# A change to a kernel

A Trainium2 kernel in Tile for eight cores. Each change is traced through the code before it is run; then its result is given, and at the end why.

## The inputs

From the reference program:

~~~python
D_MODEL = 1024
BATCH = 1
SEQ = 512
DEPTH = 2
CHUNK = 64
N_EVEN = (DEPTH + 1) // 2
N_ODD = DEPTH // 2
RMS_EPS = 1e-6
ROPE_THETA = 10000.0
DN_HEADS = 4
DN_DK = 128
DN_DV = 128
DN_CONV = 4
DN_QK = DN_HEADS * DN_DK
DN_V = DN_HEADS * DN_DV
DIFF_HEADS = 4
DIFF_HD = 64
DIFF_QK = DIFF_HEADS * 2 * DIFF_HD
DIFF_V = DIFF_HEADS * 2 * DIFF_HD
Q_BLOCK = 128
IN0_SPLITS = (3 * DN_QK if DN_QK == DN_V else 2 * DN_QK + DN_V, DN_HEADS, DN_HEADS, DN_V, DIFF_QK, DIFF_QK, DIFF_V)
IN0_WIDTH = sum(IN0_SPLITS)
MIX0_OUT = DN_V + DIFF_V
CA_HEADS = 16
CA_HD = D_MODEL // CA_HEADS
CA_LEFT_CHUNKS = 8
REL_CLIP = 256
D_FF = 2816
FFN_CONV = 3
kernel_name = "hybrid_deltanet_diffattn_chunkband_convffn"
_drawn_inputs = setup_float32
def setup_float32(seed: int = 0) -> dict:
    key = jax.random.key(0)
    ks = iter(jax.random.split(key, 40))
    def nrm(shape, scale):
        return jax.random.normal(next(ks), shape, jnp.float32) * scale
    def gain(shape):
        return 1.0 + nrm(shape, 0.02)
    dt = jnp.exp(jax.random.uniform(next(ks), (N_EVEN, DN_HEADS), jnp.float32, math.log(1e-3), math.log(1e-1)))
    return {
        "x": nrm((BATCH, SEQ, D_MODEL), 1.0),
        "even_norm_mix": gain((N_EVEN, D_MODEL)),
        "even_w_in": nrm((N_EVEN, D_MODEL, IN0_WIDTH), D_MODEL ** -0.5),
        "even_dn_conv": nrm((N_EVEN, DN_CONV, 2 * DN_QK + DN_V), DN_CONV ** -0.5),
        "even_dn_A_log": jnp.log(jax.random.uniform(next(ks), (N_EVEN, DN_HEADS), jnp.float32, 1.0, 16.0)),
        "even_dn_dt_bias": dt + jnp.log(-jnp.expm1(-dt)),
        "even_dn_norm": gain((N_EVEN, DN_DV)),
        "even_diff_lambda": nrm((N_EVEN, 4, DIFF_HD), 0.1),
        "even_diff_subln": gain((N_EVEN, 2 * DIFF_HD)),
        "even_w_out": nrm((N_EVEN, MIX0_OUT, D_MODEL), MIX0_OUT ** -0.5),
        "odd_norm_mix": gain((N_ODD, D_MODEL)),
        "odd_w_qkv": nrm((N_ODD, D_MODEL, 3 * CA_HEADS * CA_HD), D_MODEL ** -0.5),
        "odd_rel_bias": nrm((N_ODD, CA_HEADS, 2 * REL_CLIP + 1), 0.2),
        "odd_w_out": nrm((N_ODD, CA_HEADS * CA_HD, D_MODEL), (CA_HEADS * CA_HD) ** -0.5),
        "ffn_norm": gain((DEPTH, D_MODEL)),
        "ffn_w_in": nrm((DEPTH, D_MODEL, 2 * D_FF), D_MODEL ** -0.5),
        "ffn_conv_w": nrm((DEPTH, FFN_CONV, D_FF), FFN_CONV ** -0.5),
        "ffn_conv_b": nrm((DEPTH, D_FF), 0.01),
        "ffn_w_out": nrm((DEPTH, D_FF, D_MODEL), D_FF ** -0.5),
        "final_norm": gain((D_MODEL,)),
    }
def setup_float32(seed=0):
    import zlib
    import numpy as np
    out = dict(_drawn_inputs(seed))
    spreads = {}
    factors = {'even_dn_norm': 6.875,
     'even_diff_subln': 4.756,
     'odd_norm_mix': 8.0,
     'odd_rel_bias': 3.428,
     'ffn_norm': 3.089,
     'ffn_conv_b': 8.0,
     'final_norm': 2.828}
    for name, (base, spread) in spreads.items():
        noise = np.random.default_rng([zlib.crc32(name.encode()), seed]).standard_normal(out[name].shape)
        drawn = base * np.exp(spread * noise) if base else spread * noise
        out[name] = __import__('jax').numpy.asarray(drawn.astype(out[name].dtype))
    for name, factor in factors.items():
        out[name] = (out[name] * factor).astype(out[name].dtype)
    return out
def setup_inputs():
    return {k: jnp.asarray(v).astype(jnp.bfloat16) for k, v in setup_float32(0).items()}
~~~

## The kernel

This version passes the check below. Parts that the changes do not touch are left out, as marked.

~~~python
import contextlib
import math
import numpy as np
import ml_dtypes
import concourse.bass as bass
from concourse import mybir
ALLC = ("core_a", "core_b", "hbm")
F32 = mybir.dt.float32
BF = mybir.dt.bfloat16
HF = mybir.dt.float16
U16 = mybir.dt.uint16
I32 = mybir.dt.int32
AF = mybir.ActivationFunctionType
ALU = mybir.AluOpType
AX = mybir.AxisListType
EPS = 1e-6
NEG = -1.0e30
GROUPS = [list(range(8))]
NP = 4
T = 512 // NP
KC = (128, 128, 96)
LAM_INIT = 0.8 - 0.6 * math.exp(-0.3 * 0)
def input_shard_spec():
    return {
        "even_w_out": (None, None, ALLC),
        "odd_w_out": (None, None, ALLC),
        "odd_rel_bias": (None, ALLC, None),
        "odd_norm_mix": (None, ALLC),
        "ffn_norm": (None, ALLC),
        "final_norm": (ALLC,),
        "ffn_conv_w": (None, None, ALLC),
        "ffn_conv_b": (None, ALLC),
        "ffn_w_out": (None, ALLC, None),
    }
CB = {}
# ... lines 36 to 61 left out
def _rope():
    inv = 1.0 / (10000.0 ** (np.arange(0, 64, 2, dtype=np.float32) / 64.0))
    ang = inv[np.arange(128) % 32][:, None] * np.arange(512, dtype=np.float32)[None, :]
    return np.concatenate([np.cos(ang), np.sin(ang)], axis=1).astype(np.float16)
def kernel(tc, ins, outs):
    nc = tc.nc
    out = outs[0]
    cb_np = _consts()
    cdram = nc.inline_tensor(cb_np, name="kconsts")
    with (
        tc.sbuf_pool(name="sb", bufs=1) as sb,
        tc.sbuf_pool(name="wk", bufs=2) as wk,
        tc.psum_pool(name="pp", bufs=8) as pp,
        contextlib.ExitStack() as ctxs,
    ):
        _body(tc, nc, ins, out, cdram, cb_np.shape[1], sb, wk, pp, ctxs)
def _body(tc, nc, ins, out, cdram, CN, sb, wk, pp, ctxs):
    V, S, G, PE = nc.vector, nc.scalar, nc.gpsimd, nc.tensor
    ET = mybir.EngineType
    ctxs.enter_context(tc.manual_schedule(engines={ET.PE, ET.DVE, ET.Activation, ET.SP, ET.Pool}))
    z0cm = tc.sbuf_pool(name="z0", bufs=1)
    def ps(shape=(128, 512), dt=F32):
        return pp.tile(list(shape), dt, name="ps", tag="ps")
    SP = nc.sync
    W = T + 2
    DST = {}
    for p in range(NP):
        DST["oa", p] = sb.tile([128, 8, T], HF, name=f"agoa_{p}")
        DST["xa", p] = sb.tile([128, 8, W], U16, name=f"agxa_{p}")
    keys = list(DST)
    cc = [ctxs.enter_context(contextlib.ExitStack())]
    SEM = {}
    def open_block(ks):
        cc[0] = blocks.enter_context(tc.collective(replica_groups=GROUPS, shared_outs=[DST[k][:] for k in ks], sems=len(ks)))
        SEM.update({k: cc[0].sems[i] for i, k in enumerate(ks)})
# ... lines 97 to 99 left out
    cb = sb.tile([128, CN], BF, name="cb")
    S.dma_start(out=cb[:, 0:128], in_=cdram[:, 0:128])
    rowsA = z0.tile([8, 128], BF, name="rowsA")
    S.dma_start(out=rowsA[:], in_=ins["even_norm_mix"][0].rearrange("(a p) -> a p", p=128))
    def C(n, a=0, b=None):
        o, w = CB[n]
        return cb[:, o + a : o + (w if b is None else b)]
    x_sb = [z0.tile([128, 1024], BF, name=f"x{t}", tag=f"x{t}") for t in range(4)]
# ... lines 108 to 112 left out
    W0 = [z0.tile([128, 8, 128], BF, name=f"w0_{j}") for j in range(3)]
    def load_w0(j):
        SP.dma_start(out=W0[j][:], in_=wv0[:, :, bass.ds(woff + j * 512, 128)])
    h4 = pid % 4
    load_w0(1)
    wab = z0.tile([128, 8, 2], BF, name="wab")
    SP.dma_start(out=wab[:, :, 0:1], in_=wv0[:, :, bass.ds(h4 + 1536, 1)])
    SP.dma_start(out=wab[:, :, 1:2], in_=wv0[:, :, bass.ds(h4 + 1540, 1)])
    rowsB = z0.tile([14, 128], BF, name="rowsB")
# ... lines 122 to 125 left out
    alog = z0.tile([128, 2], BF, name="alog")
# ... lines 127 to 131 left out
    wg = z0.tile([128, 8, 128], BF, name="w0_g")
    SP.dma_start(out=wg[:], in_=wv0[:, :, bass.ds(h4 * 128 + 1544, 128)])
    cs = z0.tile([128, 1024], HF, name="cs")
    csd = nc.inline_tensor(_rope(), name="kcs")
    SP.dma_start(out=cs[:], in_=csd[:, :])
    lamt = z0.tile([128, 256], BF, name="lamt")
    SP.dma_start(out=lamt[:], in_=ins["even_diff_lambda"].rearrange("a b c -> a (b c)").to_broadcast([128, 256]))
    rowsC = sb.tile([4, 128], BF, name="rowsC")
# ... lines 140 to 142 left out
    rowsD = sb.tile([8, 352], BF, name="rowsD")
    SP.dma_start(out=rowsD[0:6, :], in_=ins["ffn_conv_w"].rearrange("l k c -> (l k) c"))
    SP.dma_start(out=rowsD[6:8, :], in_=ins["ffn_conv_b"][:, :])
    xo = sb.tile([128, 4, 128], BF, name="xo")
    SP.dma_start(out=xo[:], in_=ins["x"][0].rearrange("(t p) d -> p t d", p=128)[:, :, bass.ds(pid * 128, 128)])
    wo0 = sb.tile([128, 8, 128], BF, name="wo0")
    SP.dma_start(out=wo0[:], in_=ins["even_w_out"][0].rearrange("(kt p) c -> p kt c", p=128))
    WF, WD = [], []
    def load_ffn(l):
        w = sb.tile([128, 8, 2, 352], BF, name=f"wf{l}")
        src = ins["ffn_w_in"][l].rearrange("(kt p) c -> p kt c", p=128)
        for a in range(2):
            SP.dma_start(out=w[:, :, a, :], in_=src[:, :, bass.ds(pid * 352 + a * 2816, 352)])
        d = sb.tile([128, 3, 1024], BF, name=f"wd{l}")
        SP.dma_start(out=d[:, 0:2, :], in_=ins["ffn_w_out"][l][0:256].rearrange("(m p) c -> p m c", p=128))
        SP.dma_start(out=d[0:96, 2, :], in_=ins["ffn_w_out"][l][256:352])
        WF.append(w)
        WD.append(d)
# ... lines 161 to 163 left out
    for j in range(3):
        w = sb.tile([128, 8, 128], BF, name=f"w1_{j}")
        SP.dma_start(out=w[:], in_=wv1[:, :, bass.ds(pid * 128 + j * 1024, 128)])
        W1.append(w)
    scr = nc.dram_tensor("rbext", [2, 769], BF)
# ... lines 169 to 171 left out
    wo1 = sb.tile([128, 8, 128], BF, name="wo1")
    SP.dma_start(out=wo1[:], in_=ins["odd_w_out"][0].rearrange("(kt p) c -> p kt c", p=128))
    load_ffn(1)
    U = sb.tile([128, 2, 512], BF, name="U")
# ... lines 176 to 180 left out
    onec = sb.tile([128, 1], BF, name="onec")
    V.memset(onec[:], 1.0)
    onef = sb.tile([128, 1], F32, name="onef")
    V.memset(onef[:], 1.0)
    warm = sb.tile([128, 512], BF, name="warm")
    V.memset(warm[:], 0.0)
    def spin(n):
        p_ = ps()
        for _ in range(n):
            PE.matmul(p_[:], lhsT=warm[:, 0:128], rhs=warm[:], start=True, stop=True)
    lnz = sb.tile([128, 1], F32, name="lnz")
    S.activation(lnz[:], onef[:], AF.Exp)
    spin(3)
    idf = sb.tile([128, 128], F32, name="idf")
    V.tensor_copy(idf[:], ident)
    idh = sb.tile([128, 128], HF, name="idh")
    V.tensor_copy(idh[:], ident)
    mhalf = sb.tile([128, 4], F32, name="mhalf")
    G.memset(mhalf[:], -0.5)
    def rsq(v, n, scale, eps, name, addc=None, dt=F32):
        a = sb.tile([128, n], F32, name=name + "a")
        if addc is None:
            G.tensor_scalar(a[:], v, scale, eps, op0=ALU.mult, op1=ALU.add)
        else:
            G.tensor_scalar(a[:], v, scale, None, op0=ALU.mult)
            G.tensor_tensor(a[:], a[:], addc, op=ALU.add)
        r = sb.tile([128, n], dt, name=name)
        G.tensor_tensor(r[:], a[:], mhalf[:, 0:n], op=ALU.pow)
        return r
    def newton(v, n, scale, addc, name):
        a, y, t, r = (sb.tile([128, n], F32, name=name + q) for q in "aytr")
        V.scalar_tensor_tensor(a[:], v, scale, addc, op0=ALU.mult, op1=ALU.add)
        V.tensor_scalar(y[:].bitcast(I32), a[:].bitcast(I32), -0.5, float(0x5F3759DF), op0=ALU.mult, op1=ALU.add)
        for o in (y, r):
            V.tensor_tensor(t[:], y[:], y[:], op=ALU.mult)
            V.scalar_tensor_tensor(t[:], t[:], -0.5, a[:], op0=ALU.mult, op1=ALU.mult)
            V.scalar_tensor_tensor(o[:], t[:], 1.5, y[:], op0=ALU.add, op1=ALU.mult)
        return r
    def bcast(colt, n, o, eng=None):
        p_ = ps()
        for t in range(n):
            PE.matmul(p_[:, t * 128 : (t + 1) * 128], lhsT=colt[:, t : t + 1].to_broadcast([128, 128]), rhs=idf[:], start=True, stop=True)
        if eng is V:
            V.tensor_copy(o, p_[:, 0 : n * 128])
        else:
            S.activation(o, p_[:, 0 : n * 128], AF.Copy)
    prA = ps((128, 8), BF)
    PE.transpose(prA[:], rowsA[:], ident[0:8, 0:8])
    colA = sb.tile([128, 8], F32, name="colA")
    V.tensor_copy(colA[:], prA[:])
    ssq = z0.tile([128, 4], F32, name="ssq")
    junk = z0.tile([128, 1024], BF, name="junk")
    for t in range(2):
        S.activation(junk[:], x_sb[t][:], AF.Square, accum_out=ssq[:, t : t + 1])
    junk2 = z0.tile([128, 1024], BF, name="junk2")
    for t in (2, 3):
        V.scalar_tensor_tensor(junk2[:], x_sb[t][:], 1.0, x_sb[t][:], op0=ALU.mult, op1=ALU.mult, accum_out=ssq[:, t : t + 1])
    xT = [z0.tile([128, 512], HF, name=f"xT{k}") for k in range(8)]
# ... lines 239 to 251 left out
    rb0 = z0.tile([128, 512], F32, name="rb0")
    P0 = {}
    def proj_fm(j, p_=None, ks=range(8)):
        p_ = ps() if p_ is None else p_
        for k in ks:
            PE.matmul(p_[:], lhsT=W0[j][:, k, :], rhs=xT[k][:], start=(k == 0), stop=(k == 7))
        return p_
    def pre_evac(j, p_, f=1.0):
        pre = z0.tile([128, 516], HF, name=f"pre{j}")
        V.memset(pre[:, 0:4], 0.0)
        V.scalar_tensor_tensor(pre[:, 4:516], p_[:], f, rb0[:], op0=ALU.mult, op1=ALU.mult)
        P0[j] = pre
    colB = sb.tile([128, 14], F32, name="colB")
    def col_b():
        prB = ps((128, 14), BF)
        PE.transpose(prB[:], rowsB[:], ident[0:14, 0:14])
        V.tensor_copy(colB[:], prB[:])
    oT = [sb.tile([128, T], HF, name=f"oT{p}") for p in range(NP)]
# ... lines 270 to 273 left out
    def silu2(o, z, n=512):
        th = wk.tile([128, 512], HF, name="th", tag="th")
        S.activation(th[:, 0:n], z, AF.Tanh, scale=0.5)
        V.scalar_tensor_tensor(o, th[:, 0:n], 1.0, z, op0=ALU.add, op1=ALU.mult)
    col = sb.tile([128, 32], F32, name="col")
    def prep():
        prC = ps((128, 32), BF)
        PE.transpose(prC[:, 0:4], rowsC[:], ident[0:4, 0:4])
        for m, kc in enumerate(KC):
            PE.transpose(prC[0:kc, 4 + 8 * m : 12 + 8 * m], rowsD[:, m * 128 : m * 128 + kc], ident[0:8, 0:8])
        V.tensor_copy(col[:, 0:20], prC[:, 0:20])
        V.tensor_copy(col[0:96, 20:28], prC[0:96, 20:28])
    on_ = {}
    def tok_on(p, po, ro, gate):
        on_[p] = z0.tile([128, 128], HF, name=f"on{p}")
        if gate is None:
            S.activation(on_[p][:], po, AF.Copy, scale=ro)
        else:
            V.scalar_tensor_tensor(on_[p][:], po, ro, gate, op0=ALU.mult, op1=ALU.mult)
    def tok_t(p, gcol):
        pt = ps((128, T), HF)
        PE.transpose(pt[:], on_[p][:], idh[:])
        S.activation(oT[p][:], pt[:], AF.Copy, scale=gcol)
    def deltanet():
# ... lines 298 to 301 left out
        af = z0.tile([128, 2], F32, name="af")
        V.tensor_copy(af[:], alog[:])
        ea = z0.tile([128, 1], F32, name="ea")
        S.activation(ea[:], af[:, 0:1], AF.Exp)
        zz = z0.tile([128, 2, 4], F32, name="zz")
# ... lines 307 to 312 left out
        dg = z0.tile([128, 12, 128], BF, name="dg")
# ... lines 314 to 317 left out
        ez = z0.tile([128, 2, 4], F32, name="ez")
# ... lines 319 to 322 left out
        sp = z0.tile([128, 2, 4], F32, name="sp")
        V.scalar_tensor_tensor(sp[:], zz[:], 0.0, ez[:], op0=ALU.max, op1=ALU.add)
        g = z0.tile([128, 4], F32, name="g")
        V.tensor_scalar(g[:], sp[:, 0, :], ea[:], -1.0, op0=ALU.mult, op1=ALU.mult)
        gh = z0.tile([128, 2, 4], HF, name="gh")
        V.tensor_copy(gh[:, 0, :], g[:])
        V.tensor_tensor(gh[:, 1, :], g[:], gh[:, 0, :], op=ALU.subtract)
        beta = z0.tile([128, 4], F32, name="beta")
        S.activation(beta[:], sp[:, 1, :], AF.Exp, scale=-1.0)
        y = {}
        def conv(j, p_=None, taps=range(4)):
            pcv = ps() if p_ is None else p_
            for a in taps:
                PE.matmul(pcv[:], lhsT=dg[:, 4 * j + a, :], rhs=P0[j][:, 1 + a : 513 + a], start=(a == 0), stop=(a == 3))
            if 3 in taps:
                y[j] = z0.tile([128, 512], HF, name=f"y{j}")
            return pcv
# ... lines 340 to 350 left out
        ngc = z0.tile([128, 4], F32, name="ngc")
        V.tensor_scalar(ngc[:], pcol[:, 0:4], -1.0, None, op0=ALU.mult)
        sqk = wk.tile([128, 512], BF, name="sq", tag="sq")
        S.activation(sqk[:], y[1][:], AF.Square)
        DT = z0.tile([128, 4, 128], F32, name="DT", tag="x0")
# ... lines 356 to 370 left out
        cxp = z0.tile([128, 8], F32, name="cxp")
        S.activation(cxp[:], pcol[:], AF.Exp)
        kt = z0.tile([128, 4, 128], HF, name="kt")
        S.activation(kt[:], v4(pk[:]), AF.Copy)
        ssk = z0.tile([128, 4], F32, name="ssk")
        V.tensor_scalar(ssk[:], psk[:, 0:4], 4.0 * EPS, None, op0=ALU.add)
        sc = z0.tile([128, 4], F32, name="sc")
        V.reciprocal(sc[:], ssk[:])
        V.tensor_tensor(sc[:], sc[:], beta[:], op=ALU.mult)
        nsc = z0.tile([128, 4], F32, name="nsc")
        V.tensor_scalar(nsc[:], sc[:], -1.0, None, op0=ALU.mult)
        pv_ = proj_fm(2)
        NT = [z0.tile([128, 2, 128], HF, name=f"NT{h}") for h in range(2)]
        D4T = [z0.tile([128, 2, 128], HF, name=f"D4T{h}") for h in range(2)]
        D4, ImD, ImDT, Nn, L16, L64 = ([z0.tile([128, 2, 128], HF, name=f"{n}{h}") for h in range(2)] for n in ("D4", "ImD", "ImDT", "Nn", "L16", "L64"))
# ... lines 386 to 408 left out
        def mm2(dst, lhs, rhs, add=None):
            for tl in range(2):
                PE.matmul(dst[:, tl * 128 : (tl + 1) * 128], lhsT=tt(lhs, tl), rhs=tt(rhs, tl), start=True, stop=(add is None))
                if add is not None:
                    PE.matmul(dst[:, tl * 128 : (tl + 1) * 128], lhsT=idh[:], rhs=tt(add, tl), start=False, stop=True)
        def ev(name, h, src, eng):
            o = z0.tile([128, 2, 128], HF, name=f"{name}{h}", tag=f"{name.rstrip('01')}{h}")
            if eng is V:
                V.tensor_copy(o[:], v2(src))
            else:
                S.activation(o[:], v2(src), AF.Copy)
            return o
# ... lines 421 to 462 left out
        F = next(fill)
        kbg, kd, vb, qkT, qd, glb, gate, addc, sc0, late = F
        u, w, An, Qp = [], [], z0.tile([128, 8, 128], HF, name="An", tag="x1"), []
# ... lines 466 to 474 left out
        def anq(h):
# ... lines 476 to 485 left out
            q_ = z0.tile([128, 256], HF, name=f"Qp{h}")
# ... lines 487 to 489 left out
        ssn = z0.tile([128, 4], F32, name="ssn")
        og, ro = {}, {}
        def d_on(t):
            tok_on(t, og[t][:], ro[t][:], gate[:, t, :])
        def d_t(t):
            tok_t(t, colB[:, 12:13])
        for t in range(4):
            h, tl = divmod(t, 2)
            po = ps((128, 128))
            for cc in range(2):
                c, o = 2 * t + cc, cc * 64
                Sn = None
                if c < 7:
# ... lines 503 to 506 left out
                    Sn = z0.tile([128, 128], HF, name=f"S{c}")
# ... lines 508 to 522 left out
            sq_ = wk.tile([128, 128], BF, name="sqo", tag="sqo")
            S.activation(sq_[:], po[:], AF.Square, accum_out=ssn[:, t : t + 1])
            og[t] = z0.tile([128, 128], F32, name=f"og{t}")
# ... lines 526 to 537 left out
    def fillers(conv, y, sc, ssk, cxp, DT, gh, kt, pv_):
        kT = y[1]
        def halfs(j, pcv):
            th = wk.tile([128, 512], HF, name="th", tag="th")
            for i in range(2):
                sl = slice(i * 256, (i + 1) * 256)
                S.activation(th[:, sl], pcv[:, sl], AF.Tanh, scale=0.5)
                if i:
                    yield
                V.scalar_tensor_tensor(y[j][:, sl], th[:, sl], 1.0, pcv[:, sl], op0=ALU.add, op1=ALU.mult)
# ... lines 548 to 559 left out
        kbg = z0.tile([128, 4, 128], HF, name="kbg")
        kd = z0.tile([128, 4, 128], HF, name="kd")
        skd = z0.tile([128, 4], F32, name="skd")
# ... lines 563 to 583 left out
        qkT = z0.tile([128, 4, 128], HF, name="qkT")
        def qk_(t):
            V.scalar_tensor_tensor(qkT[:, t, :], pqk[:, t * 128 : (t + 1) * 128], sc[:, t : t + 1], DT[:, t, :], op0=ALU.mult, op1=ALU.mult)
# ... lines 587 to 591 left out
        vb = z0.tile([128, 4, 128], HF, name="vb")
        def vb_(t):
            S.activation(vb[:, t, :], pvt[:, t * 128 : (t + 1) * 128], AF.Copy, scale=rk[:, t : t + 1])
# ... lines 595 to 597 left out
        def gp(t, ks=range(8)):
            for k in ks:
                PE.matmul(pgt[:, t * 128 : (t + 1) * 128], lhsT=xT[k][:, t * 128 : (t + 1) * 128], rhs=wg[:, k, :], start=(k == 0), stop=(k == 7))
        r0h = z0.tile([128, 4], F32, name="r0h")
        G.tensor_scalar(r0h[:], r0[:], 0.5, None, op0=ALU.mult)
        sqq = wk.tile([128, 512], BF, name="sq", tag="sq")
# ... lines 604 to 609 left out
        glb = z0.tile([128, 8], F32, name="glb")
        S.activation(glb[:], pG[:].rearrange("p (c i) -> p c i", i=64)[:, :, 63], AF.Exp)
        eg = z0.tile([128, 512], HF, name="eg")
        S.activation(eg[:], pG[:], AF.Exp)
        qd = z0.tile([128, 512], HF, name="qd")
# ... lines 615 to 617 left out
        thg = z0.tile([128, 4, 128], HF, name="thg")
        gate = z0.tile([128, 4, 128], F32, name="gate", tag="x2")
        addc = z0.tile([128, 4], F32, name="addc")
# ... lines 621 to 624 left out
        def late(t, step):
            if t < 3:
                gp(t + 1, range(4 * step, 4 * step + 4))
            if step == 0:
                S.activation(thg[:, t, :], pgt[:, t * 128 : (t + 1) * 128], AF.Tanh, scale=r0h[:, t : t + 1])
            else:
                V.scalar_tensor_tensor(gate[:, t, :], thg[:, t, :], 1.0, pgt[:, t * 128 : (t + 1) * 128], op0=ALU.add, op1=ALU.mult)
        yield kbg, kd, vb, qkT, qd, glb, gate, addc, r0h, late
    def diff():
# ... lines 634 to 640 left out
        def rope(j):
            pr_ = ps()
            PE.matmul(pr_[:], lhsT=C("rot"), rhs=P0[j][:, 4:516], start=True, stop=True)
            a_ = wk.tile([128, 512], F32, name="ra", tag="ra")
            b_ = wk.tile([128, 512], F32, name="rb", tag="rb")
            G.tensor_tensor(a_[:], P0[j][:, 4:516], cs[:, 0:512], op=ALU.mult)
            V.tensor_tensor(b_[:], pr_[:], cs[:, 512:1024], op=ALU.mult)
            rp[j] = z0.tile([128, 512], HF, name=f"rope{j}")
            V.tensor_tensor(rp[j][:], a_[:], b_[:], op=ALU.add)
        rope(1)
        rope(0)
        vt = z0.tile([128, 4, 128], HF, name="vt")
        p_ = ps()
        for t in range(4):
            for k in range(8):
                PE.matmul(p_[:, t * 128 : (t + 1) * 128], lhsT=xT[k][:, t * 128 : (t + 1) * 128], rhs=W0[2][:, k, :], start=(k == 0), stop=(k == 7))
            S.activation(vt[:, t, :], p_[:, t * 128 : (t + 1) * 128], AF.Copy, scale=r0[:, t : t + 1])
        lp = z0.tile([128, 2, 64], F32, name="lp")
        lv = lamt[:].rearrange("p (a b c) -> p a b c", a=2, b=2)
        V.tensor_tensor(lp[:], lv[:, :, 0, :], lv[:, :, 1, :], op=ALU.mult)
        ls = z0.tile([128, 2], F32, name="ls")
        V.tensor_reduce(ls[:], lp[:], axis=AX.X, op=ALU.add)
        S.activation(ls[:], ls[:], AF.Exp)
        lam = z0.tile([128, 1], F32, name="lam")
        V.scalar_tensor_tensor(lam[:], ls[:, 0:1], LAM_INIT, ls[:, 1:2], op0=ALU.add, op1=ALU.subtract)
        nlam = z0.tile([128, 1], F32, name="nlam")
        V.tensor_scalar(nlam[:], lam[:], -1.0, None, op0=ALU.mult)
        sw = z0.tile([128, 1], F32, name="sw")
        V.tensor_scalar(sw[:], colB[:, 13:14], 1.0 - LAM_INIT, None, op0=ALU.mult)
        sm = z0.tile([128, 2, 4], F32, name="sm")
        ssn = z0.tile([128, 4], F32, name="ssn2")
        addc = z0.tile([128, 4], F32, name="addc2")
        PM, AA, AT_, OO = {}, {}, {}, {}
        def score(t):
            L = (t + 1) * 128
            for m in range(2):
                p_ = ps()
                PE.matmul(p_[:, 0:L], lhsT=rp[0][m * 64 : m * 64 + 64, t * 128 : L], rhs=rp[1][m * 64 : m * 64 + 64, 0:L], start=True, stop=False)
                PE.matmul(p_[:, L - 128 : L], lhsT=ident, rhs=C("amask"), start=False, stop=True)
                nm = wk.tile([128, 1], F32, name="nm", tag=f"nm{m}")
                V.reduce_max(nm[:], p_[:, 0:L], axis=AX.X, negate=True)
                P_ = wk.tile([128, 512], HF, name="P", tag=f"P{m}")
                S.activation(P_[:, 0:L], p_[:, 0:L], AF.Exp, bias=nm[:], accum_out=sm[:, m, t : t + 1])
                PM[t, m] = P_
        def comb(t):
            L = (t + 1) * 128
            c_ = wk.tile([128, 1], F32, name="c_", tag="c_")
            V.reciprocal(c_[:], sm[:, 1, t : t + 1])
            V.scalar_tensor_tensor(c_[:], c_[:], nlam[:], sm[:, 0, t : t + 1], op0=ALU.mult, op1=ALU.mult)
            A = wk.tile([128, 512], HF, name="A", tag="A")
            V.scalar_tensor_tensor(A[:, 0:L], PM[t, 1][:, 0:L], c_[:], PM[t, 0][:, 0:L], op0=ALU.mult, op1=ALU.add)
            AA[t] = A
            V.scalar_tensor_tensor(addc[:, t : t + 1], sm[:, 0, t : t + 1], EPS, sm[:, 0, t : t + 1], op0=ALU.mult, op1=ALU.mult)
        def trans(t):
            pt = ps((128, 512), HF)
            L = (t + 1) * 128
            for b in range(t + 1):
                PE.transpose(pt[:, b * 128 : (b + 1) * 128], AA[t][:, b * 128 : (b + 1) * 128], idh[:])
            AT_[t] = wk.tile([128, 512], HF, name="AT", tag="AT0")
            S.activation(AT_[t][:, 0:L], pt[:, 0:L], AF.Copy)
        def pv(t):
            po = ps((128, 128))
            for b in range(t + 1):
                PE.matmul(po[:], lhsT=AT_[t][:, b * 128 : (b + 1) * 128], rhs=vt[:, b, :], start=(b == 0), stop=(b == t))
            sq_ = wk.tile([128, 128], BF, name="sqo", tag="sqo")
            S.activation(sq_[:], po[:], AF.Square, accum_out=ssn[:, t : t + 1])
            OO[t] = z0.tile([128, 128], F32, name=f"oo{t}")
            V.tensor_copy(OO[t][:], po[:])
        for i in range(4 + 3):
            if i < 4:
                score(i)
            if 0 <= i - 1 < 4:
                comb(i - 1)
            if 0 <= i - 2 < 4:
                trans(i - 2)
            if 0 <= i - 3 < 4:
                t = i - 3
                pv(t)
                ro = rsq(ssn[:, t : t + 1], 1, 1.0 / 128, EPS, f"rof{t}", addc=addc[:, t : t + 1])
                tok_on(t, OO[t][:], ro[:], None)
                tok_t(t, sw[:])
    def act_table(f):
        S.activation(lnz[:], onef[:], f)
    with tc.If(pidc < 4) as cmp:
        deltanet()
    with cmp.Else():
        diff()
        prep()
        spin(26)
    z0cm.__exit__(None, None, None)
    z1 = ctxs.enter_context(tc.sbuf_pool(name="z1", bufs=1, reuse_waits="tile"))
    for nm_ in ("ob", "ra", "rb"):
        for p in range(NP):
            DST[nm_, p] = z1.tile([128, 8, T], HF, name=f"ag{nm_}_{p}")
    for nm_ in ("xb", "xc", "xd"):
        for p in range(NP):
            DST[nm_, p] = z1.tile([128, 8, W], U16, name=f"ag{nm_}_{p}")
    keys2 = [k for k in DST if k not in keys]
    gu = [[z1.tile([128, 516], HF, name=f"gu{l}_{m}") for m in range(3)] for l in range(2)]
    for l in range(2):
        for m in range(3):
            G.memset(gu[l][m][:, 0:4], 0.0)
    def gather(key, src):
        d = DST[key]
        inc = cc[0].remote_dma_broadcast_einops(d[:], src[:], remote_sem=SEM[key], repeat="R p f -> S p R f")
        cc[0].wait_inc(SEM[key], inc, acquire=[d[:]])
    def a2a(key, src):
        d = DST[key]
        inc = cc[0].remote_dma_broadcast_einops(d[:], src[:], remote_sem=SEM[key], rearrange="R p S f -> S p R f")
        cc[0].wait_inc(SEM[key], inc, acquire=[d[:]])
    for p in range(NP):
        gather(("oa", p), oT[p])
    DG = [sb.tile([128, 9, 128], BF, name=f"fdg{l}") for l in range(2)]
    hb = sb.tile([128, 32], F32, name="hb")
    def taps(l):
        for m, kc in enumerate(KC):
            yield [("xa", 2)] if l == 0 else [("act", 0, m)]
            if (l, m) == (0, 0):
                V.tensor_scalar(hb[:, 0:20], col[:, 0:20], 0.5, None, op0=ALU.mult)
                V.tensor_scalar(hb[0:96, 20:28], col[0:96, 20:28], 0.5, None, op0=ALU.mult)
                op("V", 0.15)
            for a in range(3):
                r_ = 4 + 8 * m + 3 * l + a
                V.tensor_scalar(DG[l][0:kc, 3 * m + a, :], ident[0:kc, :], col[0:kc, r_ : r_ + 1], None, op0=ALU.mult)
            due["taps", l] = op("V", 0.48) + HOP
    epsb = sb.tile([128, 1], F32, name="epsb")
    G.memset(epsb[:], EPS)
    xres = [None] * NP
    qk1 = z1.tile([128, 2, 512], HF, name="qk1")
    v1 = z1.tile([128, 4, 128], HF, name="v1")
    LAST = NP - 1
    HOP = 0.2
    free = dict.fromkeys("PVSGD", 0.0)
    due = {}
    def op(e, us, *after):
        free[e] = max([free[e]] + [t + HOP for t in after]) + us
        return free[e]
    banks = []
    ps_raw = ps
    def ps(*a):
        if len(banks) >= 8:
            free["P"] = max(free["P"], banks[-8] + HOP)
        banks.append(0.0)
        return ps_raw(*a)
    def copy_on(o, i, t, us, uv):
        if max(free["S"], t + HOP) + us <= max(free["V"], t + HOP) + uv:
            S.activation(o, i, AF.Copy)
            return op("S", us, t)
        V.tensor_copy(o, i)
        return op("V", uv, t)
    def sent(ev, t):
        t = op("G", 0.05, t)
        due[ev] = op("D", 0.74, t + 0.2) + 0.55
    def addx(p, lhs, key_in, key_out, gi, half):
        src = DST[key_in, p]
        yield [(key_in, p)]
        p_ = ps()
        for k in range(8):
            PE.matmul(p_[:, 0:T], lhsT=lhs(k), rhs=src[:, k, :], start=(k == 0), stop=(k == 7))
            if k == 0 and key_in == "oa":
                PE.matmul(p_[:, 0:T], lhsT=xo[:, p, :], rhs=ident, start=False, stop=False)
        t = op("P", 0.55)
        xn = z1.tile([128, T], F32, name=f"xr{key_out}_{p}", tag=f"xr{p}_{key_out in ('xb', 'xd')}")
        if key_in == "oa":
            V.tensor_copy(xn[:], p_[:, 0:T])
        else:
            V.scalar_tensor_tensor(xn[:], p_[:, 0:T], half, xres[p][:], op0=ALU.mult, op1=ALU.add)
        t = op("V", 0.2, t)
        xres[p] = xn
        sq = z1.tile([128, T], BF, name=f"sq{key_out}_{p}", tag=f"sq{p}")
        S.activation(sq[:], xn[:], AF.Square)
        due["sq", key_out, p] = op("S", 0.2, t) + HOP
        xg = z1.tile([128, W], U16, name=f"xg{key_out}_{p}", tag=f"xg{p}")
        S.activation(xg[:, 0:T].bitcast(HF), xn[:], AF.Copy, scale=col[:, gi : gi + 1])
        op("S", 0.2)
        yield [("sq", key_out, p)]
        p2 = ps((128, 8))
        PE.matmul(p2[:, 0:1], lhsT=sq[:], rhs=onec[:], start=True, stop=True)
        V.tensor_copy(xg[:, T:W].bitcast(F32), p2[:, 0:1])
        gather((key_out, p), xg)
        sent((key_out, p), op("V", 0.07, op("P", 0.03)))
    def msum(key, p):
        ms = z1.tile([128, 1], F32, name=f"ms{key}_{p}")
        V.tensor_reduce(ms[:], DST[key, p][:].bitcast(F32)[:, :, T // 2 : T // 2 + 1].rearrange("p r t -> p t r"), axis=AX.X, op=ALU.add)
        return ms
    R = {}
    def rms_r(key, p):
        yield [(key, p)]
        t = op("V", 0.08, due[key, p] - HOP)
        R[key, p] = rsq(msum(key, p)[:], 1, 1.0 / 1024, EPS, f"r{key}_{p}", dt=HF if key in ("xa", "xc") else F32)
        due["r", key, p] = op("G", 0.77, t) + HOP
    def rb_of(r, key, p):
        rb = z1.tile([128, T], F32, name=f"rb{key}_{p}", tag=f"rb{key == 'xb'}{p}")
        p_ = ps()
        fine = key == "xb"
        PE.matmul(p_[:, 0:T], lhsT=r[:].to_broadcast([128, 128]), rhs=idf[:] if fine else idh[:], start=True, stop=True)
        S.activation(rb[:], p_[:, 0:T], AF.Copy)
        return rb, op("S", 0.16, op("P", 0.26 if fine else 0.07))
    def ffn(l, p, key, out_key):
        xa = DST[key, p][:].bitcast(HF)
        c0 = 4 + p * T
        yield [("r", key, p)]
        rb, trb = rb_of(R[key, p], key, p)
        act, q_, tq = {}, {}, {}
        def proj(m, a):
            kc = KC[m]
            p_ = ps()
            for k in range(8):
                PE.matmul(p_[0:kc, 0:T], lhsT=WF[l][:, k, a, m * 128 : m * 128 + kc], rhs=xa[:, k, 0:T], start=(k == 0), stop=(k == 7))
            t = op("P", 0.53)
            if a == 0:
                V.tensor_tensor(gu[l][m][0:kc, c0 : c0 + T], p_[0:kc, 0:T], rb[0:kc, :], op=ALU.mult)
                due["g", l, p] = op("V", 0.2, t, trb) + HOP
            else:
                act[m] = z1.tile([128, T], HF, name=f"act{l}_{p}_{m}", tag=f"act{p % 2}_{m}")
                V.tensor_tensor(act[m][0:kc, :], p_[0:kc, 0:T], q_[m][0:kc, :], op=ALU.mult)
                due["act", l, p] = op("V", 0.2, t) + HOP
        def conv(m):
            kc = KC[m]
            c_ = ps()
            for a in range(3):
                PE.matmul(c_[0:kc, 0:T], lhsT=DG[l][0:kc, 3 * m + a, 0:kc], rhs=gu[l][m][0:kc, c0 - 2 + a : c0 - 2 + a + T], start=(a == 0), stop=(a == 2))
            t = op("P", 0.2)
            bi = slice(10 + 8 * m + l, 11 + 8 * m + l)
            th = z1.tile([128, T], HF, name=f"th{l}_{p}_{m}", tag=f"th{p % 2}_{m}")
            S.activation(th[0:kc, :], c_[0:kc, 0:T], AF.Tanh, scale=0.5, bias=hb[0:kc, bi])
            t = op("S", 0.25, t)
            q_[m] = z1.tile([128, T], F32, name=f"q{l}_{p}_{m}", tag=f"q{p % 2}_{m}")
            V.scalar_tensor_tensor(q_[m][0:kc, :], c_[0:kc, 0:T], col[0:kc, bi], rb[0:kc, :], op0=ALU.add, op1=ALU.mult)
            op("V", 0.26, t)
            tq[m] = th
        def gate(m):
            kc = KC[m]
            V.scalar_tensor_tensor(q_[m][0:kc, :], tq[m][0:kc, :], 1.0, q_[m][0:kc, :], op0=ALU.add, op1=ALU.mult)
            op("V", 0.2)
        proj(0, 0)
        yield []
        proj(1, 0)
        yield []
        proj(2, 0)
        yield [("taps", l)] + ([("g", l, p - 1)] if p else [])
        conv(0)
        conv(1)
        gate(0)
        proj(0, 1)
        yield [("g", l, p)]
        conv(2)
        gate(1)
        proj(1, 1)
        yield []
        gate(2)
        proj(2, 1)
        yield [("act", l, p), "blk"]
        last = (l, p) == (1, LAST)
        if last:
            act_table(AF.Sqrt)
        sg = z1.tile([128, 8, T], HF, name=f"sg{l}_{p}", tag=f"sg{p}")
        for q in range(2):
            po = ps()
            for d in range(4 * q, 4 * q + 4):
                for m in range(3):
                    kc = KC[m]
                    PE.matmul(po[:, (d % 4) * T : (d % 4 + 1) * T], lhsT=WD[l][0:kc, m, d * 128 : (d + 1) * 128], rhs=act[m][0:kc, :], start=(m == 0), stop=(m == 2))
            t = op("P", 0.8)
            t = copy_on(sg[:, 4 * q : 4 * q + 4, :], po[:].rearrange("p (a t) -> p a t", a=4), t, 0.48, 0.6)
            if q == 0:
                t0_ = t
                yield []
        a2a((out_key, p), sg)
        sent((out_key, p), max(t, t0_))
    def qkv(p):
        xa = DST["xb", p][:].bitcast(HF)
        yield [("r", "xb", p)]
        r = R["xb", p]
        rb, trb = rb_of(r, "xb", p)
        for j in range(2):
            p_ = ps()
            for k in range(8):
                PE.matmul(p_[:, 0:T], lhsT=W1[j][:, k, :], rhs=xa[:, k, 0:T], start=(k == 0), stop=(k == 7))
            due["k", p] = op("V", 0.2, op("P", 0.53), trb) + HOP
            V.scalar_tensor_tensor(qk1[:, j, p * T : (p + 1) * T], p_[:, 0:T], 0.125 if j == 0 else 1.0, rb[:], op0=ALU.mult, op1=ALU.mult)
            yield []
        pv = ps()
        for k in range(8):
            PE.matmul(pv[:, 0:128], lhsT=xa[:, k, 0:T], rhs=W1[2][:, k, :], start=(k == 0), stop=(k == 7))
        due["v", p] = op("S", 0.25, op("P", 0.53)) + HOP
        S.activation(v1[:, p, :], pv[:, 0:128], AF.Copy, scale=r[:, 0:1])
    o1 = [z1.tile([128, T], HF, name=f"o1_{p}") for p in range(NP)]
    def attn(t_, h):
        L = (t_ + 1) * 128
        hs = slice(h * 64, h * 64 + 64)
        yield [("k", q) for q in range(t_ + 1)]
        p_ = ps()
        PE.matmul(p_[:, 0:L], lhsT=C("flip"), rhs=U[:, h, 512 - L : 512], start=True, stop=False)
        PE.matmul(p_[:, L - 128 : L], lhsT=ident, rhs=C("amask"), start=False, stop=False)
        PE.matmul(p_[:, 0:L], lhsT=qk1[hs, 0, t_ * 128 : L], rhs=qk1[hs, 1, 0:L], start=False, stop=True)
        t = op("V", 0.07 + L * 1.04e-3, op("P", 0.07 + L * 1.24e-3))
        due["ex", t_, h] = op("S", 0.25 + L * 0.8e-3, t) + HOP
        nm = z1.tile([128, 1], F32, name=f"nm{t_}_{h}")
        V.reduce_max(nm[:], p_[:, 0:L], axis=AX.X, negate=True)
        P_ = z1.tile([128, 512], HF, name=f"P{t_}_{h}", tag=f"P{t_ % 2}{h}")
        sm = z1.tile([128, 1], F32, name=f"sm{t_}_{h}")
        S.activation(P_[:, 0:L], p_[:, 0:L], AF.Exp, bias=nm[:], accum_out=sm[:])
        yield [("ex", t_, h)]
        V.reciprocal(sm[:], sm[:])
        V.tensor_scalar(P_[:, 0:L], P_[:, 0:L], sm[:], None, op0=ALU.mult)
        op("V", 0.07)
        due["sc", t_, h] = op("V", 0.13 + L * 0.27e-3, free["V"]) + HOP
        yield [("sc", t_, h)]
        pt = ps((128, 512), HF)
        for b in range(t_ + 1):
            PE.transpose(pt[:, b * 128 : (b + 1) * 128], P_[:, b * 128 : (b + 1) * 128], idh[:])
        t = op("P", 0.066 * (t_ + 1))
        A_ = z1.tile([128, 512], HF, name=f"AT{t_}_{h}", tag=f"AT{t_ % 2}{h}")
        due["at", t_, h] = copy_on(A_[:, 0:L], pt[:, 0:L], t, 0.06 + L * 0.83e-3, 0.07 + L * 0.52e-3) + HOP
        yield [("at", t_, h)] + [("v", q) for q in range(t_ + 1)]
        po = ps((128, 128))
        for b in range(t_ + 1):
            PE.matmul(po[hs, :], lhsT=v1[:, b, hs], rhs=A_[:, b * 128 : (b + 1) * 128], start=(b == 0), stop=(b == t_))
        due["o1", t_, h] = t = copy_on(o1[t_][hs, :], po[hs, :], op("P", 0.066 * (t_ + 1)), 0.16, 0.2)
        if ("o1", t_, 1 - h) in due:
            gather(("ob", t_), o1[t_])
            sent(("ob", t_), t)
    def final(p):
        xa = DST["xd", p][:].bitcast(HF)
        yield [("r" if p < LAST else "sq", "xd", p)]
        if p < LAST:
            r = R["xd", p]
        else:
            yield [("xd", p)]
        P_ = []
        for q in range(2):
            p_ = ps((128, 512), HF)
            for k in range(4):
                PE.transpose(p_[:, k * 128 : (k + 1) * 128], xa[:, 4 * q + k, 0:T], idh[:])
            t = op("P", 0.27)
            P_.append(p_)
        if p == LAST:
            ms = msum("xd", p)
            sr = z1.tile([128, 1], F32, name="sr")
            S.activation(sr[:], ms[:], AF.Sqrt, scale=1.0 / 1024, bias=epsb[:])
            r = z1.tile([128, 1], F32, name="rf")
            V.reciprocal(r[:], sr[:])
        op("V", 0.39, t)
        op("S", 0.57, t)
        for q in range(2):
            ob = z1.tile([128, 512], BF, name=f"ob{p}_{q}", tag=f"ob{p % 2}{q}")
            if q == 0:
                V.tensor_scalar(ob[:], P_[q][:], r[:], None, op0=ALU.mult)
                nc.sync.dma_start(out=out[0, p * T : (p + 1) * T, 0:512], in_=ob[:])
            else:
                S.activation(ob[:], P_[q][:], AF.Copy, scale=r[:])
                S.dma_start(out=out[0, p * T : (p + 1) * T, 512:1024], in_=ob[:])
    def second_block():
        yield [("xa", p) for p in range(NP)]
        blocks.close()
        open_block(keys2)
        due["blk"] = 0.0
    PRIO = dict.fromkeys(("xa", "xb", "xc", "xd"), (-1, -1, -1, -1))
    PRIO["blk"], PRIO["taps"] = (-2,), (-1, -1)
    for k, f in (("O0", 0), ("R0", 0), ("O1", 0), ("R1", 0), ("Q", 4), ("A", 8), ("F0", 20), ("F1", 30), ("E", 40)):
        PRIO[k] = tuple(f + p for p in range(NP))
    wo = lambda w: lambda k: w[:, k, :]
    eye = lambda k: idh[:]
    tasks = []
    def add(kind, p, g):
        tasks.append([PRIO[kind][p], len(tasks), g, next(g)])
    for l in range(2):
        add("taps", l, taps(l))
    for p in range(NP):
        due["oa", p] = (0.3, 0.3, 0.6, 3.2)[p]
        add("O0", p, addx(p, wo(wo0), "oa", "xa", 0, None))
        add("F0", p, ffn(0, p, "xa", "ra"))
        add("R0", p, addx(p, eye, "ra", "xb", 2, 0.5))
        add("Q", p, qkv(p))
        add("A", p, attn(p, 0))
        add("A", p, attn(p, 1))
        add("O1", p, addx(p, wo(wo1), "ob", "xc", 1, 1.0))
        add("F1", p, ffn(1, p, "xc", "rb"))
        add("R1", p, addx(p, eye, "rb", "xd", 3, 0.5))
        add("E", p, final(p))
        for k in ("xa", "xb", "xc", "xd")[: 4 - (p == LAST)]:
            add(k, p, rms_r(k, p))
    add("blk", 0, second_block())
    while tasks:
        able = [(max([due[e] for e in t[3] if t[0] > -2], default=0.0), t) for t in tasks if all(e in due for e in t[3])]
        ready = [x for x in able if x[0] <= free["P"] + 0.05]
        if ready:
            t = min(ready, key=lambda x: x[1][:2])[1]
        else:
            when, t = min(able, key=lambda x: (x[0], x[1][:2]))
            gap = when - free["P"]
            if gap > 0.6:
                spin(min(int((gap - 0.3) / 0.3), 8))
            free["P"] = when
        was, nb = dict(free), len(banks)
        try:
            t[3] = next(t[2])
        except StopIteration:
            tasks.remove(t)
        for j in range(nb, len(banks)):
            banks[j] = max([free[e] for e in "PVS" if free[e] > was[e]], default=0.0)
~~~

## The check

Each version is built for the chip and then run in the instruction-level simulator with its race detector on. The run must end, and the outputs must be finite and agree with the reference within bounds. A version can fail by a data race, a semaphore race, a deadlock, NaN or inf, wrong values, a read of memory that it has not written, or a refusal by the build. The simulator fills memory that was never written with NaN and refuses most reads of bytes that still belong to an earlier tile. Tile gives a tile its slot at its first write; tiles of one tag take their slots in the order in which the code first writes them, while other ready work may be reordered; a deadlock over slots is found when the kernel is built.

## Change 1, to the kernel above

~~~diff
--- before.py
+++ after.py
@@ -998,8 +998,17 @@
         due["blk"] = 0.0
     PRIO = dict.fromkeys(("xa", "xb", "xc", "xd"), (-1, -1, -1, -1))
     PRIO["blk"], PRIO["taps"] = (-2,), (-1, -1)
-    for k, f in (("O0", 0), ("R0", 0), ("O1", 0), ("R1", 0), ("Q", 4), ("A", 8), ("F0", 20), ("F1", 30), ("E", 40)):
-        PRIO[k] = tuple(f + p for p in range(NP))
+    PRIO.update(
+        O0=(7, 12, 14, 11),
+        F0=(18, 21, 25, 29),
+        R0=(3, 4, 5, 17),
+        Q=(28, 26, 24, 23),
+        A=(19, 13, 16, 20),
+        O1=(2, 9, 22, 0),
+        F1=(33, 34, 31, 35),
+        R1=(10, 6, 8, 1),
+        E=(30, 32, 27, 15),
+    )
     wo = lambda w: lambda k: w[:, k, :]
     eye = lambda k: idh[:]
     tasks = []
~~~

### Trace

1. The diff has one hunk. The loop that gave each kind `f + p` is replaced by `PRIO.update(...)` with 36 hand-set numbers for `O0, F0, R0, Q, A, O1, F1, R1, E`. The entries for `xa..xd`, `blk` and `taps` stay. No shape, tag, semaphore or index changes. The numbers decide the order in which the `while tasks` loop emits instructions, and so the order of reads and writes on `qk1`, `gu`, the `p % 2` tags and the PSUM ring.

2. Legality and coverage. Each tuple has `NP` = 4 entries, so `PRIO[kind][p]` is in range. `t[0] > -2` is still false only for `blk`. No operand is new, so no space or engine rule is touched. All cores run the same loop with the same model times, so the exchanges keep one common order.

3. What orders two tasks? A task may run when all its keys are in `due`; among those with time <= `free["P"] + 0.05`, the smallest priority runs. A key therefore protects data by itself only if it is set no earlier than the step that emits the last write it stands for. Two keys are set early:
 - `due["k", p]` is set inside `for j in range(2)`, before `qk1[:, 1, ...]` is written by j = 1.
 - `due["g", l, p]` is set by each `proj(m, 0)`; after `proj(0, 0)` it exists although `gu[l][1]` and `gu[l][2]` of block p are unwritten.
 Before the change Q (4..7) beat A (8..11) and `F1` rose with p, which covered both gaps. Now `A=(19,13,16,20)` beats `Q=(28,26,24,23)`, and `F1` of p = 2 (31) beats p = 1 (34).

4. Start of the model, by hand. O0(0) runs at 0.3 and O0(1) next. The xa keys become 4.36, 5.10, 5.84 and 7.15. `blk` opens as soon as all four are in `due`. F0(0) starts at 5.61, interleaved with F0(1), and ends near 13.65. F0(1) ends near 18.19, and F0(2) ends at 23.72. F0 priorities still rise with p, and at each F0 conv the preceding block has already run `proj(2, 0)`: F0(0) at 7.27 before F0(1)'s conv at 11.12, F0(1) at 11.12 before F0(2)'s conv at 18.75, F0(2) at 18.75 before F0(3)'s conv at 26.63. The first FFN layer keeps its halo.

5. Does attention slip between the two halves of `qkv`?
 - Q0: j = 0 ends at P = 25.57 with `k,0` = 26.17. Attention is not ready, so j = 1 runs and ends at 26.10.
 - Q1: j = 0 ends near 28.43 with `k,1` about 29.52. The short R0(2) sum and the P scaling come first, and then j = 1 at 28.46.
 - Q2: j = 0 ends at 34.36 with `k,2` = 34.8. Attention 1 inserts 0.13 of transposes, reaching 34.49, still early for 34.8. j = 1 follows.
 - Q3: j = 0 ends at 49.69 with `k,3` about 50.34; only the rms task enters, which takes no PE time. j = 1 follows.
 In this estimate that gap is not hit, though the margin for Q2 is about 0.3.

6. Tag `P{t_ % 2}{h}`: attention 0 finishes its last transposes by about 31.36, and attention 2 first writes near 36. The order is clean. Attention 1 likewise ends near 36 before attention 3 near 50.8.

7. The second FFN. `ob0` arrives at 35.33 and gives `r,xc,0` = 41.67. F1(0) starts at 41.69; its three `a = 0` projections end by 43.9, and its convolutions and `a = 1` projections by 46.67. Then it waits for `act,1,0` = 47.27. In that wait F1(1), whose `r,xc,1` = 45.02, is the ready task: it emits `proj(0, 0)`, ending at P = 47.30, with `due["g",1,1]` = 47.9. It yields `[]` at priority 34.

8. Who runs next? F1(0) at 33 is ready and emits both halves of its down projection, to P = 48.9. Q3 has `r,xb,3` about 48.95, inside the 0.05 window. It takes three steps at priority 23, to about 50.75. Then `attn(3, 0)` and `attn(3, 1)` at 20 take the PE to about 52. R1(0) at 10 follows, `rb,0` having arrived near 51.5. Through most of this F1(1) at 34 stays behind.

9. Meanwhile `xc2` arrives at 49.08 and `r,xc,2` comes due about 51.39. So after 52 both F1(2) at 31 and F1(1) at 34 are ready, and F1(2) wins. Its `proj(0,0)`, `proj(1,0)` and `proj(2,0)` are separated by `yield []`, which is ready at once. Its next wait is `yield [("taps", l)] + ([("g", l, p - 1)] if p else [])`: taps came due near 22, and `("g",1,1)` has been in `due` since step 7. It passes.

10. What does F1(2) then read? `conv(1)` uses `gu[l][m][0:kc, c0 - 2 + a : c0 - 2 + a + T]` with c0 = 4 + 2*128 = 260. For a = 0 that is columns 258..385. Block 1 owns columns 132..259, so 258 and 259 belong to F1(1). In `gu[1][1]` they are written only by F1(1)'s `proj(1, 0)`, which in this estimate has likely not been emitted. The projections of the other blocks write their own columns, and `G.memset(gu[l][m][:, 0:4], 0.0)` covers columns 0..3.

11. Can dependency tracking repair this? The read is emitted before the write, and PE and Vector are under `manual_schedule` with both engines listed. The later write becomes a write after a read; nothing makes the matmul wait for it. The `z1` pool also follows the closed `z0` pool, so the bytes are either never written or hold earlier data.

12. How sensitive is step 8? If the borderline 48.95 missed its window, F1(1) would get one slot and write `proj(1, 0)`. Then `proj(2, 0)` could still trail, and F1(2)'s `conv(2)`, gated by its own `("g",1,2)`, would then read columns 258 and 259 of `gu[1][2]` unwritten. F1(1) needs two slots before F1(2) becomes ready, while higher-priority Q3 and attention 3 fill most of that span. Whether the fault hangs on one rounding is not settled by these sums.

13. Remaining place: F1(2) shares `act0_m`, `th0_m` and `q0_m` with F1(0), which emitted its last reads by 48.9. That reuse is ordered.

14. Forecast. The new order lets F1(2)'s convolution read the two halo columns of block 1 before their writer is emitted. That is a read of unwritten bytes, met before any wrong output could be compared. NaN in the result is the next way it could show. The times are hand sums, so a shift that spares it remains possible.

Verdict before the run: it reads memory that it has not written, or goes out of bounds (chance of passing: 12 in 100).

### Result

The version read memory that it had not written, or went out of bounds.

~~~text
concourse.bass_interp.WorkerFailure: Worker process crashed during simulation: 1 (exit code 1), 2 (exit code 1), 3 (exit code 1), 4 (exit code 1), 5 (exit code 1), 6 (exit code 1), 7 (exit code 1), 8 (exit code 1)
Worker 1 raised RuntimeError: Attempt to read data for sbuf tensor qk1_1389 (id: 295) accessed memory that's potentially conflicting with
- Y10_733 (line 415, id: 141)
- M2T10_737 (line 415, id: 142)
~~~

## Trying a fix

The message says a read of `qk1` met bytes still marked as those of `Y10` and `M2T10`, likely `z0` tiles from `ev`. So part of `qk1` was read before its first write. Step 3 names the gap, and step 5 wrongly clears it. `qkv` sets `due["k", p]` in the pass j = 0, before `qk1[:, 1, ...]` is written. With Vector idle the key lies 0.6 past PE, so one `addx` sum of 0.55 between the halves brings it into the 0.05 window. `A=(19,13,16,20)` then beats `Q=(28,26,24,23)`, and `attn` reads `qk1[hs, 1, 0:L]`. The repair must publish each key only with its last write; this keeps all 36 priorities. The same slip stands at `due["g", l, p]`, which step 10 exploits, and at `due["taps", l]`.

~~~diff
--- before.py
+++ after.py
@@ -763,5 +763,7 @@
                 r_ = 4 + 8 * m + 3 * l + a
                 V.tensor_scalar(DG[l][0:kc, 3 * m + a, :], ident[0:kc, :], col[0:kc, r_ : r_ + 1], None, op0=ALU.mult)
-            due["taps", l] = op("V", 0.48) + HOP
+            t = op("V", 0.48) + HOP
+            if m == 2:
+                due["taps", l] = t
     epsb = sb.tile([128, 1], F32, name="epsb")
     G.memset(epsb[:], EPS)
@@ -851,5 +853,7 @@
             if a == 0:
                 V.tensor_tensor(gu[l][m][0:kc, c0 : c0 + T], p_[0:kc, 0:T], rb[0:kc, :], op=ALU.mult)
-                due["g", l, p] = op("V", 0.2, t, trb) + HOP
+                t = op("V", 0.2, t, trb) + HOP
+                if m == 2:
+                    due["g", l, p] = t
             else:
                 act[m] = z1.tile([128, T], HF, name=f"act{l}_{p}_{m}", tag=f"act{p % 2}_{m}")
@@ -918,5 +922,7 @@
             for k in range(8):
                 PE.matmul(p_[:, 0:T], lhsT=W1[j][:, k, :], rhs=xa[:, k, 0:T], start=(k == 0), stop=(k == 7))
-            due["k", p] = op("V", 0.2, op("P", 0.53), trb) + HOP
+            t = op("V", 0.2, op("P", 0.53), trb) + HOP
+            if j == 1:
+                due["k", p] = t
             V.scalar_tensor_tensor(qk1[:, j, p * T : (p + 1) * T], p_[:, 0:T], 0.125 if j == 0 else 1.0, rb[:], op0=ALU.mult, op1=ALU.mult)
             yield []
~~~

Attention can no longer be emitted before both halves of `qk1`, nor a convolution before all three blocks of `gu` or all of `DG`. No tile, bank or semaphore count changes. The waits form no cycle: `F1` of block 2 waits for block 1, whose projections need nothing from block 2. The remaining risk is the shifted order on the `p % 2` and `t_ % 2` tags; their earlier users should be finished well before reuse, so a pass is likely. Chance of passing: 85 in 100.

The patched version passed the check.

The run confirms the three delayed keys together; no hunk ran alone, so those for `gu` and `DG` are unproven, and the block of `qk1` that was hit and the task emitted between its halves stay unknown. The patched version was not run on a chip. It cures the fault, keeps all 36 priorities, and gives up only emission inside the gaps. The link of `Y10` and `M2T10` to `ev` was a guess at left-out lines. Reuse of tag `P{t_ % 2}{h}` still has no key.

## Why change 1 failed

The rule comes from the emission loop: a `due` key on which another task relies to read data must, unless the priorities already keep that task behind, be set no earlier than the step, between two yields, that emits the last write it stands for. Within that step the key may come before the write, as in the patched `qkv`, since no other task can come between. Before the change Q at 4..7 stood ahead of A at 8..11, so the second half of `qkv` was emitted before attention. A chip would be harmed (not run): the matmul is emitted before its writer, so the write becomes a write after a read, and the matmul computes scores from stale bytes on any machine.

The trace in hindsight. The outcome was reached by a wrong cause: the blamed buffer was `gu`, the reported one is `qk1`. Step 3 did name the true gap. Its count "Two keys are set early" is short, though: `due["taps", l]` is also set on every trip of `for m, kc in enumerate(KC)`, before the later parts of `DG[l]` are written; the message does not report that buffer.

Step 5 is false: "In this estimate that gap is not hit"; the run read unwritten `qk1`. Its "k,2 = 34.8" is also wrong: 34.36 + 0.2 + 0.2 + 0.2 gives at least 34.96. Step 14's "lets F1(2)'s convolution read the two halo columns" is not what the message reports.

The `gu` fault of steps 7 to 12 is undecided. The failing run stopped at `qk1`, and the patched version closes both gaps at once. The gap in the `gu` key is real in the code, but no run shows that these priorities reach it.

To carry over. When priorities in such an emission loop are reordered, check that each readiness key another task relies on is set no earlier than the step that emits the last write it stands for. A gap found there should not be dismissed on hand-summed model times.
